# A change to a kernel

A Trainium2 kernel in raw Bass. Each change is traced through the code before it is run; then its result is given, and at the end why.

## The inputs

From the reference program:

~~~python
D_MODEL = 1024
BATCH = 1
SEQ = 256
DEPTH = 2
N_HEADS = 16
N_KV_HEADS = 4
HEAD_DIM = D_MODEL // N_HEADS
GROUP = N_HEADS // N_KV_HEADS
QKV_DIM = (N_HEADS + 2 * N_KV_HEADS) * HEAD_DIM
ROT_DIM = HEAD_DIM // 4
ROPE_THETA = 500000.0
MOBA_BLOCK = 256
MOBA_TOPK = 3
MOBA_QCHUNK = 16
SWA_WINDOW = 128
D_FF = 3584
N_EXPERTS = 8
TOP_K = 2
PLE_DIM = 256
LN_EPS = 1e-5
N_EVEN = (DEPTH + 1) // 2
N_ODD = DEPTH // 2
DN_HEADS = 4
DN_HEAD_DIM = 128
DN_WIDTH = DN_HEADS * DN_HEAD_DIM
DN_CONV = 4
DN_CHUNK = 64
SWA_HEADS = 8
SWA_HEAD_DIM = 64
SWA_WIDTH = SWA_HEADS * SWA_HEAD_DIM
DILATED_CONFIGS = ((128, 1), (512, 4), (2048, 16))
ATTN_BLOCK = 128
ROPE_DIM = SWA_HEAD_DIM // 4
D_MIX = DN_WIDTH + SWA_WIDTH
IN_SPLITS = (3 * DN_WIDTH, DN_WIDTH, DN_HEADS, DN_HEADS, SWA_WIDTH, SWA_WIDTH, SWA_WIDTH)
IN_WIDTH = sum(IN_SPLITS)
D_FF_2 = 2816
FFN_CONV = 3
NORM_EPS = 1e-6
_drawn_inputs = setup_inputs
def setup_inputs(seed=0):
    out = dict(first_inputs(seed))
    for name, value in second_inputs(seed + 1).items():
        if name != "x":
            out[name + "_2"] = value
    return out
def setup_inputs(seed=0):
    import zlib
    import numpy as np
    out = dict(_drawn_inputs(seed))
    spreads = {}
    factors = {'sinks': 5.671, 'post_ffn_norm_2': 3.32}
    for name, (base, spread) in spreads.items():
        noise = np.random.default_rng([zlib.crc32(name.encode()), seed]).standard_normal(out[name].shape)
        drawn = base * np.exp(spread * noise) if base else spread * noise
        out[name] = __import__('jax').numpy.asarray(drawn.astype(out[name].dtype))
    for name, factor in factors.items():
        out[name] = (out[name] * factor).astype(out[name].dtype)
    return out
~~~

## The kernel

This version passes the check below. Parts that the changes do not touch are left out, as marked.

~~~python
from contextlib import ExitStack
import numpy as np
import concourse.bass as bass
from concourse import mybir
F32R = mybir.dt.float32r
F32 = mybir.dt.float32
I32 = mybir.dt.int32
ALU = mybir.AluOpType
ACT = mybir.ActivationFunctionType
AXX = mybir.AxisListType.X
P = 128
S = 256
# ... lines 13 to 19 left out
NE = 8
UNIT = 2048
WARM_START, WARM_LN, WARM_RMS = 6, 5, 4
RAW = 6
SPLIT = 3
# ... lines 25 to 32 left out
VSLOTS = 2
PUT_AT, GET_AT = 12, 20
# ... lines 35 to 78 left out
    at, cols, n = {}, [], 0
    for name, a in parts.items():
        a = np.asarray(a, dtype=np.float32)
        at[name] = (n, a.shape[1])
# ... lines 83 to 88 left out
class Events:
    def __init__(self, nc, ctx, plan, tag):
        self.nc, self.ctx, self.plan, self.tag = nc, ctx, plan, tag
        self.turn, self.marked, self.seen = None, None, 0
    def new(self, name, step=1):
        return Event(self, name, step)
    def loop(self, turn):
        return Turns(self, turn)
class Turns:
    def __init__(self, events, turn):
        self.events, self.turn = events, turn
    def __enter__(self):
        self.events.turn, self.events.marked = self.turn, {}
    def __exit__(self, *_):
        ev = self.events
# ... lines 104 to 106 left out
        ev.turn = ev.marked = None
class Event:
    counts = False
    def __init__(self, events, name, step):
        self.ev, self.name, self.step, self.n = events, events.tag + name, step, 0
        self.sem = events.ctx.enter_context(events.nc.semaphore(self.name)) if step else None
    def _turns(self):
        per = self.ev.plan.per.get(self.name, 0)
        return self.ev.turn * per if self.ev.turn is not None and per else 0
    def mark(self, *key):
        self.n += self.step or 1
        if self.ev.marked is not None:
            self.ev.marked[self] = self.ev.marked.get(self, 0) + (self.step or 1)
            self.ev.plan.in_loop.add((self.name, key))
        self.ev.plan.value[self.name, key] = self.n
        return self.sem, self.step
    def at(self, *key):
        value = self.ev.plan.value
        v = value[self.name, key] if self.ev.plan.counted else value.get((self.name, key), 1)
        if self.counts:
            self.ev.seen = max(self.ev.seen, v + (self.ev.turn is None and (self.name, key) in self.ev.plan.in_loop)
                               * (NE - 1) * self.ev.plan.per.get(self.name, 0))
        if self.ev.turn is not None:
            return self.sem, v + self._turns()
        if (self.name, key) in self.ev.plan.in_loop:
            v += (NE - 1) * self.ev.plan.per.get(self.name, 0)
        return self.sem, v
    def last(self):
        return self.sem, self.n + self._turns()
class Groups(Event):
    counts = True
class Free(Event):
    def opened(self, groups):
# ... lines 140 to 143 left out
        if self.ev.marked is not None:
# ... lines 145 to 147 left out
    def mark(self, *key):
        use = 1
        for before, n in self.ev.plan.opens.get(self.name, ()):
            if before < self.ev.seen:
                use = max(use, n)
        self.ev.plan.value[self.name, key] = use
        if self.ev.marked is not None:
            self.ev.plan.in_loop.add((self.name, key))
        return self.sem, 1
def build_program(nc, A, plan, debug=None):
    cst_np, cst_at = constants()
    NC = cst_np.shape[1]
    with ExitStack() as ctx:
        def sb(name, shape, dt=F32):
            return ctx.enter_context(nc.sbuf_tensor(name, shape, dt))
        raw = sb("raw", [P, RAW, UNIT])
        w_hi = sb("w_hi", [P, SPLIT, UNIT], F32R)
        w_lo = sb("w_lo", [P, SPLIT, UNIT], F32R)
        cst = sb("cst", [P, NC])
        X = sb("X", [P, NT, DM])
        R = sb("R", [P, NT, DM])
        xT = [sb(f"xT_{part}", [P, KC, S], F32R) for part in ("hi", "lo")]
        aT = [sb(f"aT_{part}", [P, KC, S], F32R) for part in ("hi", "lo")]
# ... lines 171 to 180 left out
        def carve(start, shapes):
# ... lines 182 to 191 left out
            assert at <= ARENA, at
# ... lines 193 to 231 left out
        def C(name, a=0, b=None):
            at, n = cst_at[name]
            return cst[:, at + a:at + (n if b is None else b)]
# ... lines 235 to 273 left out
        wr_s = [sb(f"wr_{part}", [P, KC, NE], F32R) for part in ("hi", "lo")]
# ... lines 275 to 279 left out
        def events(tag):
# ... lines 281 to 284 left out
            E.groups = Groups(ev, "groups", 1)
# ... lines 286 to 288 left out
            E.loaded = [ev.new(f"loaded{s}", 16) for s in range(RAW)]
            E.hi = ev.new("hi_ready")
            E.lo = ev.new("lo_ready")
            E.put = ev.new("ye_stored", 16)
            return E
        M = events("")
        V = events("ovf_")
        for event in V.free + [V.groups]:
            event.n = 1
        ev = M.ev
# ... lines 299 to 319 left out
        def turn_before(event, *key):
            sem, v = event.at(*key)
            return sem, v - plan.per.get(event.name, 0)
# ... lines 323 to 325 left out
            for L in range(4):
                if L < 2:
                    yield from [(("qkv", L, i), "wu_qkv", (L, i)) for i in (4, 5, 0, 1, 2, 3)]
                    yield from [(("wo", L, i), "wu_o", (L, i)) for i in (0, 2, 1, 3)]
                else:
                    yield from [(("in", L, i), "wu_in", (L - 2, i)) for i in (6, 7, 2, 3, 0, 1, 4, 5, *range(8, 14))]
                    yield from [(("wo", L, i), "wu_out", (L - 2, i)) for i in (0, 2, 1, 3)]
                if L == 1:
                    yield (("experts",), None, None)
                else:
                    n = FFN_STEPS[L]
                    gu, dw, pre = ("wu_ffn_gu", "wu_ffn_d", ()) if L == 0 else ("wu_up", "wu_down", (L - 2,))
                    for s in range(n):
                        yield (("gu", L, s, 0), gu, pre + (s, 0))
                        yield (("gu", L, s, 1), gu, pre + (s, 1))
                        if 0 < s < n - 2:
                            yield (("dn", L, s - 1), dw, pre + (s - 1,))
                    for s in range(n - 3, n):
                        yield (("dn", L, s), dw, pre + (s,))
                if L < 2:
                    yield from [(("pg", L, i), "wu_pg", (L, i)) for i in range(3)]
                    yield (("pp", L), "wu_pp", (L,))
                    yield (("pg", L, 3), "wu_pg", (L, 3))
        def expert_order():
            def gu(f):
                return [(("gu", f, h, i), ("wu_eg", "wu_eu")[h], (f, i)) for h in range(2) for i in range(2)]
            def down(f):
                return [(("dn", f, i), "wu_ed", (f, i)) for i in range(2)]
            out = gu(0)
            for f in range(EXP_STEPS):
                if f + 1 < EXP_STEPS:
                    out += gu(f + 1)
                if f:
                    out += down(f - 1)
# ... lines 360 to 366 stand in the diff
                expert_base = n
                n += NE * len(EXPERT)
            else:
                unit_at[key] = n
                n += 1
        whole = {unit_at["pp", L] for L in range(2)}
        last_read = plan.value.setdefault("last_read", {})
        after = expert_base + NE * TURN
        def split_no(i):
            return i - sum(1 for w in whole if w < i)
        def place(i):
            return split_no(i) % SPLIT
        def key_of(i):
# ... lines 380 to 387 stand in the diff
            return raw[:, slot, :]
        def index(key, base=None):
            return unit_at[key] if base is None else base + order.index(key)
        order = [k for k, _, _ in EXPERT]
        def unit(E, pe, key, base=None):
            i = index(key, base)
            pe.wait_ge(*E.lo.at("unit", key_of(i)))
            return w_hi[:, place(i), :], w_lo[:, place(i), :]
        def released(E, i, *key):
            last_read[E.ev.tag, i] = key
        def reader(E, i):
            if E is M and expert_base <= i < after:
                i = expert_base + (i - expert_base) % TURN
            return E.groups.at(*last_read.get((E.ev.tag, i), ("none",)))
        def split_hi(E, ac, i):
            src = wait_loaded(E, ac, i)
            back = i - SPLIT - (1 if any(i - SPLIT <= w < i for w in whole) else 0)
            if E is V and i < SPLIT:
                ac.wait_ge(E.groups.sem, 1 + E.ev.turn * plan.per.get("ovf_groups", 0))
            elif back >= 0:
                ac.wait_ge(*reader(E, back))
# ... lines 409 to 415 stand in the diff
            if i in whole and E is M:
                return
            j = i + SPLIT
            if E is V and j >= TURN:
                return
            if E is M and base is None and i < expert_base <= j:
                return
            if E is M:
                j += sum(1 for w in whole if i < w <= j)
                if j in whole:
                    j += 1
            if j < n_units:
                split(E, eng, j)
        n_units = n
        block = ctx.enter_context(nc.Block())
        @block.sync
        def _(sp):
            def overflow_loads():
                sp.wait_ge(*flag_done.at())
                r = sp.value_load(flag_i[0:1, 0:1], min_val=0, max_val=1)
                with sp.If(r > 0):
                    sp.wait_ge(*M.put.at("last"))
                    sp.dma_start(yg_own[0, P:S, :], moe["ye"]).then_inc(*V.put.mark("first"))
                    for i in range(after, after + RAW):
                        wait_loaded(M, sp, i)
                    with sp.Fori(0, NE) as e:
                        with V.ev.loop(e):
                            sp.wait_ge(V.groups.sem, e * plan.per.get("ovf_groups", 0) + 1)
# ... lines 444 to 456 stand in the diff
            for key, arr, idx in stream_order():
                if key == ("experts",):
                    with sp.Fori(0, NE) as e:
# ... lines 460 to 477 stand in the diff
                    sp.dma_start(yg[NE * S:NE * S + P, :], moe["ye"]).then_inc(*M.put.mark("last"))
                    overflow_loads()
                    for t in range(NT):
                        sp.wait_ge(*high_in[t].at(t))
                i = unit_at[key]
                if i >= RAW:
                    old = i - RAW
# ... lines 485 to 492 stand in the diff
            sp.wait_ge(*stored.last())
        @block.gpsimd
        def _(gp):
            def load(*loads):
                for dst, src, key in loads:
                    gp.dma_start(dst, src).then_inc(*params.mark())
                for dst, src, key in loads:
                    plan.value[params.name, key] = params.n
            def load_vec(v):
                s = v % VSLOTS
                if v >= VSLOTS:
                    old = v - VSLOTS
                    if old >= 8:
                        gp.wait_ge(*x_ready.at(2, "mix" if old == 8 else "ffn", 1))
                    elif old % 2 == 0:
                        gp.wait_ge(*vec_used.at(old))
                    else:
                        gp.wait_ge(*x_ready.at(old // 4, "mix" if old % 4 == 1 else "ffn", 1))
                gp.dma_start(vec[:, s, :], A["vecs"][v]).then_inc(*vecs[s].mark())
            def load_mask(n):
                gp.dma_start(msk[:, :], A["masks"][n]).then_inc(*mask_in.mark())
            def load_both():
                gp.wait_ge(*params.last())
                for L in (2, 3):
                    load((wba[:, L - 2, :, :], A["wba"][L - 2], ("wba", L)), (cw[:, L - 2, :, :], A["cw"][L - 2], ("cw", L)),
                         (prew[:, L - 2, :, :], A["prew"][L - 2], ("prew", L)))
            def load_layer(L):
                gp.wait_ge(*params.last())
                load((fcw[:, :, :], A["fcw"][L - 2], ("fcw", L)), (onorm[:, :], A["onorm"][L - 2], ("onorm", L)))
            gp.dma_start(cst[:, :], A["cst"]).then_inc(*consts.mark())
            load((pos_i[:, :], A["positions"], ("pos",)), (sinks, A["sinks"], ("sinks",)))
            load_mask(0)
            gp.wait_ge(*params.last())
            load((X[:, :, :], A["x"].rearrange("(t p) d -> p t d", p=P), ("X",)),
                 (alog, A["alog"], ("alog",)), (dtb, A["dtb"], ("dtb",)), (wr[:, :, :], A["wr"], ("wr",)))
            load_vec(0)
            load_vec(1)
            for e in range(NE + 1):
                gp.dma_start(xg[e * S:e * S + P, :], A["x"][0:P, :]).then_inc(*filled.mark())
                gp.dma_start(yg[e * S + P:(e + 1) * S, :], A["x"][P:S, :]).then_inc(*filled.mark())
            gp.dma_start(yg[NE * S:NE * S + P, :], A["x"][0:P, :]).then_inc(*filled.mark())
# ... lines 534 to 544 left out
            def collect():
# ... lines 546 to 549 left out
                with gp.If(r > 0):
                    gp.wait_ge(*V.put.at("own"))
# ... lines 552 to 564 left out
            for L in range(2):
# ... lines 566 to 570 left out
                load((pT, A["pT"][L], ("pT", L)))
# ... lines 572 to 588 left out
            if debug:
                k = 0
                for L, w in debug["dump"]:
                    gp.wait_ge(*x_ready.at(L, w, 1))
                    gp.dma_start(A["dbg"][k].rearrange("(t p) d -> p t d", p=P), X[:, :, :]).then_inc(*stored.mark("dbg", k))
                    k += 1
        @block.tensor
        def _(pe):
            def open_bank(E, b):
                before, n = E.free[b].opened(E.groups)
                if before:
                    pe.wait_ge(E.free[b].sem, n)
                return bank[b]
            def turn_tile(stage, t, ready, scaled=False):
                pe.wait_ge(*ready(t))
                for g in range(2):
                    o = open_bank(M, turn_bank(stage, t, g))
                    for c in range(4):
                        dst, src = o[:, c * P:(c + 1) * P], X[:, t, (4 * g + c) * P:(4 * g + c + 1) * P]
                        if scaled:
                            mm = nc.tensor.matmul(dst, src, diag[:, t, :], start=True, stop=True)
                        else:
                            mm = nc.tensor.transpose(dst, src, ident)
# ... lines 612 to 618 left out
            def keep_warm(n, b):
                if M.free[b].n:
                    pe.wait_ge(M.free[b].sem, M.free[b].n)
# ... lines 622 to 628 left out
            def part(name, L, units, n, lhs, b0, i, t):
                key = (units, L, 2 * n + i)
                u = unit(M, pe, key)
# ... lines 632 to 635 left out
                last = (name, L, n, t) if i else ("unit",) + key
# ... lines 637 to 640 left out
            def features(o, key_a, key_b, cols, name_a, names_b, units=range(2), stage=None):
                for i, key in ((i, (key_a, key_b)[i]) for i in units):
# ... lines 643 to 645 left out
                    u = unit(M, pe, key)
# ... lines 647 to 779 left out
            def dense_ffn(L):
                n = FFN_STEPS[L]
                def gate_up(s):
                    o = [open_bank(M, 4 + 2 * (s % 2) + half) for half in range(2)]
                    features(o, ("gu", L, s, 0), ("gu", L, s, 1), lambda half, m: half * 256 + m * P,
                             ("unit", "gu", L, s, 0), [("gu", L, s, 0), ("gu", L, s, 1)],
                             stage=None if s else (L, "mix"))
                def down(s, tiles=range(NT)):
                    d = unit(M, pe, ("dn", L, s))
# ... lines 789 to 828 left out
                nc.tensor.matmul(o[:, 0:NE], C("before"), memb[:, 0, :], start=True, stop=True)
                nc.tensor.matmul(o[:, NE:2 * NE], ones, memb[:, 0, :], start=True, stop=False)
                nc.tensor.matmul(o[:, NE:2 * NE], C("before"), memb[:, 1, :], start=False, stop=True)
# ... lines 832 to 853 left out
            def experts(E, tag, base):
                if E is V:
                    gather(E, tag, "own")
                    gathered(E, tag, "own")
                def gate_up(f):
                    for half in range(2):
                        o = open_bank(E, 4 + 2 * (f % 2) + half)
                        for i in range(2):
                            key = ("gu", f, half, i)
                            u = unit(E, pe, key, base)
# ... lines 864 to 866 left out
                            name = (tag, "unit") + key if i == 0 else (tag, "gu", f, half)
                            mm.then_inc(*E.groups.mark(*name))
                            released(E, index(key, base), *name)
                def turn(f):
# ... lines 871 to 875 left out
                def down(f):
                    o = [open_bank(E, nb) if f == 0 else bank[nb] for nb in range(2)]
                    for i in range(2):
                        key = ("dn", f, i)
                        d = unit(E, pe, key, base)
# ... lines 881 to 888 left out
                        name = (tag, "unit") + key if i == 0 else (tag, "dn", f)
# ... lines 890 to 892 left out
                for f in range(EXP_STEPS):
                    if f + 1 < EXP_STEPS:
                        gate_up(f + 1)
                    turn(f)
                    if f:
                        down(f - 1)
                    if E is M and f == EXP_STEPS - 1:
                        turn_tokens()
                down(EXP_STEPS - 1)
                if E is M:
                    gathered(E, tag, "next")
            def delta(L):
# ... lines 905 to 912 left out
                def lengths(name, src, b):
                    o = open_bank(M, b)
                    for t in range(NT):
                        for h in range(DN_H):
                            c = t * DN_H + h
                            mm = nc.tensor.matmul(o[:, c:c + 1], src[:, h, t * P:(t + 1) * P], ones[:, 0:1], start=True, stop=True)
                    mm.then_inc(*M.groups.mark(name, L))
                def project(nb, b0, units=range(2)):
                    features([bank[b0 + j] for j in range(2)], ("in", L, 2 * nb), ("in", L, 2 * nb + 1),
                             lambda j, m: (2 * j + m) * P, ("unit", "in", L, 2 * nb),
# ... lines 923 to 1081 left out
                tile_ready(stage, 1, (0,))
                gate(0, 0, 1)
                tile_ready(stage, 1, (1,))
                gate(0, 1, 1)
                gate(1, 0, 0)
                gate(1, 1, 0)
                gate(1, 0, 1)
                if L == 0:
                    turn_tile((1, "in"), 0, lambda t: x_ready.at(0, "ple", t))
                gate(1, 1, 1)
            for L in range(2):
                if L == 0:
                    pe.wait_ge(*consts.at())
                    keep_warm(WARM_START, 6)
                    pe.wait_ge(*xs_ready.at("first"))
                mixer(L)
                turn_tile((L, "mix"), 0, lambda t: x_ready.at(L, "mix", t))
                keep_warm(WARM_LN, 6)
                turn_tile((L, "mix"), 1, lambda t: x_ready.at(L, "mix", t))
                if L == 0:
                    dense_ffn(0)
                else:
                    router()
                    gather(M, "moe", "first")
                    pe.wait_ge(*flag_done.at())
                    r = pe.value_load(flag_i[0:1, 0:1], min_val=0, max_val=1)
                    gathered(M, "moe", "first")
                    with pe.Fori(0, NE) as e:
                        with ev.loop(e):
                            experts(M, "moe", expert_base)
                    with pe.If(r > 0):
                        with pe.Fori(0, NE) as e:
                            with V.ev.loop(e):
                                experts(V, "ovf", 0)
                        for h in range(2):
# ... lines 1117 to 1123 stand in the diff
                    turn_tile((L, which), t, lambda t: prenorm.at(L, which, t), True)
                def gate_part(i, t):
                    tile_ready((L, "in"), t, (i,))
                    part("in", L, "in", 3, xT, 4, i, t)
                enter("in", 0)
                gate_part(0, 0)
                enter("in", 1)
                gate_part(1, 0)
                gate_part(0, 1)
                gate_part(1, 1)
                delta(L)
                local_attention(L)
                enter("mix", 0)
                keep_warm(WARM_RMS, turn_bank((L, "mix"), 1, 0))
                enter("mix", 1)
                dense_ffn(L)
        @block.scalar
        def _(ac):
            def wait_self(E=M):
                ac.wait_ge(*E.act.last())
            def walk(*key):
                ahead(M, split_hi, ac, key)
            def copy_T(stage, L, t):
                for g in range(2):
                    b = turn_bank(stage, t, g)
                    if L < 2:
                        ac.wait_ge(*M.groups.at("tx", stage, t, g))
                        src = bank[b][:, :].rearrange("p (c n) -> p c n", n=P)
                    else:
                        ac.wait_ge(*M.free[b].at("xT", stage, t, g))
                        src = turned_in[:, 2 * t + g, :, :]
                    nc.scalar.copy(xT[0][:, 4 * g:4 * g + 4, t * P:(t + 1) * P], src) \
                        .then_inc(*M.act.mark("xT", stage, t, g))
            def block_out(name, L, n, b0, dst, scale=1.0, tiles=range(NT)):
                for t in tiles:
# ... lines 1159 to 1161 left out
            def copy_heads(L, key, banks, dst):
                for t in range(NT):
                    ac.wait_ge(*M.groups.at("qkT", L, t, key))
                    nc.scalar.copy(dst[:, :, t * P:(t + 1) * P], bank[banks + t][:, :].rearrange("p (c n) -> p c n", n=P)) \
# ... lines 1166 to 1181 left out
            def turned(L, p):
                for e in range(2):
# ... lines 1184 to 1186 left out
                    nc.scalar.copy(att["pt"][:, e, :], bank[6 + e][:, 0:384]).then_inc(*M.free[6 + e].mark("pt", L, 2 * p + e))
            def heads_out(L, p, out0):
                ac.wait_ge(*M.groups.at("pv", L, p))
                nc.scalar.copy(aT[0][:, out0 + p, :], bank[2 + p % 2][:, 0:S]).then_inc(*M.act.mark("aT", L, p))
# ... lines 1191 to 1218 left out
            def local_attention(L):
                copy_heads(L, 0, 4, local_qT)
                copy_heads(L, "k", 6, local_kT)
                for t in range(NT):
                    ac.wait_ge(*M.groups.at("oT", L, t))
                    nc.scalar.copy(aT[0][:, 0:4, t * P:(t + 1) * P], bank[t][:, :].rearrange("p (c n) -> p c n", n=P)) \
# ... lines 1225 to 1241 left out
            def root(L, which, t, src, scale, eps):
                ac.wait_ge(*stats.at(L, which, t))
                nc.scalar.activation(sd[:, t:t + 1], src, ACT.Sqrt, bias=eps, scale=scale).then_inc(*rooted.mark(L, which, t))
# ... lines 1245 to 1265 left out
            def dense_act(L):
                n = FFN_STEPS[L]
                for s in range(n):
                    b = 4 + 2 * (s % 2)
                    walk("gu", L, s, 0)
                    if L == 0:
# ... lines 1272 to 1279 left out
                        continue
# ... lines 1281 to 1299 left out
            def gathered(E, tag, which):
                for g in range(2):
                    ac.wait_ge(*E.groups.at(tag, which, "ga", g))
                    nc.scalar.copy(xe[0][:, 4 * g:4 * g + 4, :], bank[2 + g][:, :].rearrange("p (c n) -> p c n", n=P)) \
                        .then_inc(*E.act.mark(tag, which, "xe", g))
            def experts(E, tag, base):
                def walk(*key):
                    ahead(E, split_hi, ac, key, base)
                if E is V:
                    for i in range(SPLIT):
# ... lines 1310 to 1324 left out
                def turned(f):
# ... lines 1326 to 1328 left out
                    nc.scalar.copy(hTe[0][:, f % 2, :], bank[2 + f % 2][:, :]).then_inc(*E.act.mark(tag, "hTe", f))
# ... lines 1330 to 1333 left out
                for f in range(EXP_STEPS):
# ... lines 1335 to 1339 left out
                    if E is M and f == EXP_STEPS - 1:
# ... lines 1341 to 1343 left out
                ac.wait_ge(*(M.put.at("before") if E is M else turn_before(V.put, "own")))
                for h in range(2):
                    nc.scalar.copy(moe["ye"][:, h * 512:(h + 1) * 512], bank[h][:, :]).then_inc(*E.free[h].mark(tag, "ye", h))
                walk("dn", EXP_STEPS - 1, 1)
            def delta(L):
# ... lines 1349 to 1368 left out
                nc.scalar.copy(dn["baT"], bank[6][0:16, 0:S]).then_inc(*M.free[6].mark("ba", L))
# ... lines 1370 to 1375 left out
                nc.scalar.activation(eb[:, :, DN_H:8], eb[:, :, DN_H:8], ACT.Ln, bias=1.0).then_inc(*M.act.mark("sp", L))
# ... lines 1377 to 1415 left out
                for n in range(1, LEVELS):
                    if n == LEVELS - 1:
                        block_out("in", L, 5, 6, qk2[:, :, 512:1024])
                    for t in range(NT):
                        mine = slice(t * DN_H, (t + 1) * DN_H)
                        ac.wait_ge(*M.groups.at("lv", L, n, "X", t))
                        nc.scalar.copy(dn["Xl"][:, mine, :], bank[t][:, :].rearrange("p (h n) -> p h n", n=P)) \
                            .then_inc(*M.free[t].mark("lv", L, n, "X", t))
                        if n > 1:
                            ac.wait_ge(*M.groups.at("lv", L, n - 1, "DT", t))
                            nc.scalar.copy(dn["DT"][:, mine, :], bank[4 + t][:, :].rearrange("p (h n) -> p h n", n=P)) \
# ... lines 1427 to 1431 left out
                nc.scalar.copy(dn["u"][:, 0:DN_H, :].rearrange("p a b -> p (a b)"), bank[0][:, :]).then_inc(*M.free[0].mark("u", L, 0))
                ac.wait_ge(*M.groups.at("u", L, 1))
                nc.scalar.copy(dn["u"][:, DN_H:, :].rearrange("p a b -> p (a b)"), bank[1][:, :]).then_inc(*M.free[1].mark("u", L, 1))
                ac.wait_ge(*M.groups.at("wT", L))
                nc.scalar.copy(dn["wT"].rearrange("p a b -> p (a b)"), bank[4][:, :]).then_inc(*M.free[4].mark("wT", L))
                ac.wait_ge(*M.groups.at("state", L))
                nc.scalar.copy(dn["state"].rearrange("p a b -> p (a b)"), bank[5][:, :]).then_inc(*M.free[5].mark("state", L))
# ... lines 1439 to 1446 left out
            M.ev.seen = V.ev.seen = 0
            ac.wait_ge(*first_x.at())
            nc.scalar.copy(xT[0][:, :, :], Rf.rearrange("p (c n) -> p c n", n=S)).then_inc(*M.act.mark("xT", "first"))
            for i in range(SPLIT):
# ... lines 1451 to 1457 left out
            for L in range(2):
# ... lines 1459 to 1470 left out
                copy_T((L, "mix"), L, 1)
                if L == 0:
                    dense_act(0)
                    want_root()
                    norm_root(L, "ffn", 0)
                    walk("dn", L, FFN_STEPS[L] - 2)
                    walk("dn", L, FFN_STEPS[L] - 1)
                    norm_root(L, "ffn", 1)
                    copy_T((L, "ffn"), L, 0)
                    copy_T((L, "ffn"), L, 1)
                else:
                    ac.wait_ge(*params.at("wr"))
                    nc.scalar.copy(wr_s[0][:, :, :], wr[:, :, :]).then_inc(*M.act.mark("wr"))
                    for i in range(2):
                        split_hi(M, ac, expert_base + i)
                    ac.wait_ge(*M.groups.at("router"))
                    nc.scalar.copy(moe["lgT"][0:NE, :], bank[0][0:NE, 0:S]).then_inc(*M.free[0].mark("router"))
                    for t in range(NT):
                        ac.wait_ge(*x_ready.at(L, "mix", t))
                        ins = nc.scalar.activation(R[:, t, :], X[:, t, :], ACT.Copy, scale=ALPHA)
                    ins.then_inc(*M.act.mark("scaled"))
                    ac.wait_ge(*decided.at("m"))
                    nc.scalar.activation(w2, w2, ACT.Exp).then_inc(*M.act.mark("w2"))
                    for i in range(2, SPLIT):
                        split_hi(M, ac, expert_base + i)
                    gathered(M, "moe", "first")
                    with ac.Fori(0, NE) as e:
                        with ev.loop(e):
                            experts(M, "moe", expert_base)
                    ac.wait_ge(*flag_done.at())
                    r = ac.value_load(flag_i[0:1, 0:1], min_val=0, max_val=1)
                    with ac.If(r > 0):
                        with ac.Fori(0, NE) as e:
                            with V.ev.loop(e):
# ... lines 1505 to 1513 stand in the diff
                    copy_T((L, "ffn"), L, 0)
                    norm_root(L, "ffn", 1)
                    copy_T((L, "ffn"), L, 1)
                def sigmoid(nb, t):
                    ac.wait_ge(*M.groups.at("pg", L, nb, t))
                    nc.scalar.activation(att["sg"][:, 2 * nb + t, :], bank[2 * nb + t][:, :], ACT.Sigmoid) \
                        .then_inc(*M.free[2 * nb + t].mark("pg", L, nb, t))
                sigmoid(0, 0)
                walk("pg", L, 0)
                sigmoid(0, 1)
                walk("pg", L, 1)
                sigmoid(1, 0)
                walk("pg", L, 2)
                if L == 0:
                    copy_T((1, "in"), 1, 0)
                else:
                    squares_of(2, "in", 0, x_ready.at(1, "ple", 0))
                sigmoid(1, 1)
            for L in range(2, 4):
                if L == 2:
                    want_root()
                    root_of(L, "in", 0)
                    sum_squares(L, "in", 1, x_ready.at(1, "ple", 1))
                    copy_T((L, "in"), L, 0)
                    ac.wait_ge(*params.at("prew", 3))
                    nc.scalar.copy(wba_s[:, :, :, 0:8], wba[:, :, :, :]).then_inc(*M.act.mark("wba"))
                    walk("pg", 1, 3)
                    copy_T((L, "in"), L, 1)
                delta(L)
                local_attention(L)
                walk("wo", L, 0)
                want_root()
                half_squares(L, "mix", 0, wo_halves)
                walk("wo", L, 2)
# ... lines 1548 to 1568 left out
        def _(ve):
# ... lines 1570 to 1579 left out
            def rest_T(stage, L, t, parts=range(2)):
                for g in parts:
# ... lines 1582 to 1587 left out
                    if L < 2:
                        V_.tensor_tensor(dst, bank[b][:, :].rearrange("p (c n) -> p c n", n=P), hi, ALU.subtract) \
                            .then_inc(*M.free[b].mark("xT", stage, t, g))
                    else:
                        V_.tensor_tensor(dst, turned_in[:, 2 * t + g, :, :], hi, ALU.subtract) \
                            .then_inc(*xs_ready.mark(stage, t, g))
            def vec_row(v):
                s = v % VSLOTS
                ve.wait_ge(vecs[s].sem, 16 * (v // VSLOTS + 1))
                return vec[:, s, :]
            def rope(L, blocks, h0, h1, cos, sin, tiles=range(NT)):
                n_h = h1 - h0
                for t in tiles:
# ... lines 1601 to 1611 left out
                    step(V_.tensor_tensor(x1, tm[0], tm[1], ALU.subtract))
# ... lines 1613 to 1620 left out
            def scores(L, p):
                i, b = p % 2, 4 * (1 - p % 2)
                if p == 0:
                    ve.wait_ge(mask_in.sem, 16 * (L + 1 if L < 2 else 2 * L))
# ... lines 1625 to 1649 left out
            def heads_rest(L, p, out0):
                ve.wait_ge(*M.groups.at("pv", L, p))
                ve.wait_ge(*M.act.at("aT", L, p))
                V_.tensor_tensor(aT[1][:, out0 + p, :], bank[2 + p % 2][:, 0:S], aT[0][:, out0 + p, :].bitcast(F32), ALU.subtract) \
# ... lines 1654 to 1676 left out
            def local_attention(L):
                for t in range(NT):
                    ve.wait_ge(*M.groups.at("oT", L, t))
                    ve.wait_ge(*M.act.at("oT", L, t))
                    V_.tensor_tensor(aT[1][:, 0:4, t * P:(t + 1) * P], bank[t][:, :].rearrange("p (c n) -> p c n", n=P),
                                     aT[0][:, 0:4, t * P:(t + 1) * P].bitcast(F32), ALU.subtract) \
# ... lines 1683 to 1696 left out
            def norm_tile(L, which, v, t, take):
# ... lines 1698 to 1704 left out
                ins = V_.scalar_tensor_tensor(R[:, t, :], R[:, t, :], mv[:, t, 0:1], g, ALU.subtract, ALU.mult)
# ... lines 1706 to 1714 left out
            def post_products(L, which, v, t, halves):
                w = vec_row(v)
                for name, th, nb, b, key in halves:
                    if th != t:
                        continue
# ... lines 1720 to 1749 left out
            def dense_dve(L):
                n = FFN_STEPS[L]
                for s in range(n):
                    b = 4 + 2 * (s % 2)
                    walk("gu", L, s, 0)
                    if L == 0:
# ... lines 1756 to 1765 left out
                        continue
# ... lines 1767 to 1790 left out
            def split_hidden(L, s):
# ... lines 1792 to 1795 left out
                V_.tensor_tensor(hT[1][:, s % 2, :, :], h, hT[0][:, s % 2, :, :].bitcast(F32), ALU.subtract) \
                    .then_inc(*hidden.mark(L, s))
            ranks = bank[6][:, 0:2 * NE].rearrange("p (a b) -> p a b", b=NE)
            def route():
# ... lines 1800 to 1815 left out
                V_.tensor_tensor(w2, top2[:, :, 1], top2[:, :, 0], ALU.subtract).then_inc(*decided.mark("m"))
# ... lines 1817 to 1821 left out
            def rows_and_gates():
# ... lines 1823 to 1839 left out
                chain(V_.tensor_tensor(wlo, w2, w1, ALU.subtract))
                chain(V_.tensor_tensor(swap, swap, wlo, ALU.mult))
                step(V_.tensor_tensor(wlo, w1, swap, ALU.add))
                V_.tensor_tensor(whi, w2, swap, ALU.subtract).then_inc(*y_rows_ready.mark())
# ... lines 1844 to 1850 left out
            def rest_x(E, tag, which):
                for g in range(2):
                    ve.wait_ge(*E.groups.at(tag, which, "ga", g))
                    ve.wait_ge(*E.act.at(tag, which, "xe", g))
                    V_.tensor_tensor(xe[1][:, 4 * g:4 * g + 4, :], bank[2 + g][:, :].rearrange("p (c n) -> p c n", n=P),
                                     xe[0][:, 4 * g:4 * g + 4, :].bitcast(F32), ALU.subtract) \
                        .then_inc(*E.free[2 + g].mark(tag, which, "xe", g))
            def experts(E, tag, base, e, tile):
                def walk(*key):
                    ahead(E, split_lo, ve, key, base)
                if E is V:
                    select(E, tag, "own", e, tile)
                    for i in range(SPLIT):
# ... lines 1864 to 1878 left out
                def rest_h(f):
                    ve.wait_ge(*E.groups.at(tag, "tr", f))
                    ve.wait_ge(*E.act.at(tag, "hTe", f))
                    V_.tensor_tensor(hTe[1][:, f % 2, :], bank[2 + f % 2][:, :], hTe[0][:, f % 2, :].bitcast(F32), ALU.subtract) \
                        .then_inc(*E.free[2 + f % 2].mark(tag, "hTe", f))
                hidden_of(0)
                for f in range(EXP_STEPS):
# ... lines 1886 to 1891 left out
                    if E is M and f == EXP_STEPS - 1:
# ... lines 1893 to 1895 left out
            def delta(L):
# ... lines 1897 to 1910 left out
                def spread(dst, src, key):
                    V_.tensor_copy(dst, src.rearrange("p a b -> p (a b)").unsqueeze(2).to_broadcast([P, N_DN, P])) \
# ... lines 1913 to 1926 left out
                ve.wait_ge(*M.act.at("sp", L))
# ... lines 1928 to 1942 left out
                ve.wait_ge(mask_in.sem, 16 * (2 * L - 1))
# ... lines 1944 to 2009 left out
                for t in range(NT):
                    ve.wait_ge(*inverse.at(L, 0, "LT", t))
                    step(V_.tensor_tensor(dn["DT"][:, half[t], :], idb, dn["LT"][:, half[t], :], ALU.subtract))
                for t in range(NT):
                    ve.wait_ge(*M.groups.at("lv", L, 0, "X", t))
                    V_.tensor_tensor(dn["D"][:, half[t], :], idb, bank[t][:, :].rearrange("p (h n) -> p h n", n=P), ALU.subtract) \
# ... lines 2016 to 2019 left out
                for n in range(1, LEVELS):
# ... lines 2021 to 2023 left out
                    for t in range(NT):
# ... lines 2025 to 2028 left out
                        V_.tensor_tensor(dst, dst, bank[b + t][:, :].rearrange("p (h n) -> p h n", n=P), ALU.subtract) \
# ... lines 2030 to 2056 left out
                V_.tensor_tensor(dn["vn"].rearrange("p a b -> p (a b)"), dn["u"][:, DN_H:, :].rearrange("p a b -> p (a b)"),
                                 bank[1][:, :], ALU.subtract).then_inc(*M.free[1].mark("ws", L))
# ... lines 2059 to 2077 left out
            M.ev.seen = V.ev.seen = 0
            ve.wait_ge(*M.act.at("xT", "first"))
            V_.tensor_tensor(xT[1][:, :, :], Rf.rearrange("p (c n) -> p c n", n=S), xT[0][:, :, :].bitcast(F32), ALU.subtract) \
                .then_inc(*xs_ready.mark("first"))
            for i in range(SPLIT):
# ... lines 2083 to 2102 left out
            chain(V_.tensor_tensor(ang, ang, rnd, ALU.subtract))
# ... lines 2104 to 2107 left out
            for L in range(2):
# ... lines 2109 to 2131 left out
                walk("wo", L, 3)
                if L == 1:
                    ve.wait_ge(*M.act.at("wr"))
                    V_.tensor_tensor(wr_s[1][:, :, :], wr[:, :, :], wr_s[0][:, :, :].bitcast(F32), ALU.subtract).then_inc(*wsmall.mark("wr"))
                if L == 0:
                    dense_dve(0)
                    for t in range(NT):
                        norm_tile(L, "ffn", 4 * L + 2, t, take_y)
                    rest_T((L, "ffn"), L, 0)
                    walk("dn", 0, FFN_STEPS[0] - 2)
                    rest_T((L, "ffn"), L, 1)
                    walk("dn", 0, FFN_STEPS[0] - 1)
                else:
                    for i in range(2):
                        split_lo(M, ve, expert_base + i)
                    route()
                    select(M, "moe", "first", 0, 0)
                    rows_and_gates()
                    for i in range(2, SPLIT):
                        split_lo(M, ve, expert_base + i)
                    rest_x(M, "moe", "first")
                    step(V_.memset(moe["ye"], 0.0), M, "moe", "zeroed")
                    with ve.Fori(0, NE) as e:
                        with ev.loop(e):
                            experts(M, "moe", expert_base, e, 0)
                    ve.wait_ge(*M.free[1].at("moe", "ye", 1))
                    ve.wait_ge(*flag_done.at())
                    r = ve.value_load(flag_i[0:1, 0:1], min_val=0, max_val=1)
                    with ve.If(r > 0):
                        for n, event in enumerate(V.free + [V.groups]):
                            V_.memset(tick[:, n:n + 1], 0.0).then_inc(event.sem, 1)
                        with ve.Fori(0, NE) as e:
                            with V.ev.loop(e):
                                experts(V, "ovf", 0, e, 1)
# ... lines 2166 to 2172 stand in the diff
                        ve.wait_ge(*low_added.at(t))
                        cols = slice(nb * 512, (nb + 1) * 512)
                        chain(V_.scalar_tensor_tensor(R[:, t, cols], moe["y"][:, 1, t, cols], whi[:, t:t + 1], R[:, t, cols],
                                                      ALU.mult, ALU.add))
                    for t in range(NT):
                        norm_tile(L, "ffn", 4 * L + 2, t, take_rows)
                        rest_T((L, "ffn"), L, t)
                def gated_by(nb, t):
                    ve.wait_ge(*M.free[2 * nb + t].at("pg", L, nb, t))
                    ve.wait_ge(*M.groups.at("pp", L, nb, t))
                    V_.tensor_tensor(att["sg"][:, 2 * nb + t, :], att["sg"][:, 2 * nb + t, :], bank[4 + 2 * nb + t][:, :], ALU.mult) \
                        .then_inc(*M.free[4 + 2 * nb + t].mark("pp", L, nb, t))
                    ve.wait_ge(*M.free[4 + 2 * nb + t].at("pp", L, nb, t))
                    x = X[:, t, nb * 512:(nb + 1) * 512]
                    ins = V_.tensor_tensor(x, x, att["sg"][:, 2 * nb + t, :], ALU.add)
                    if nb:
                        ins.then_inc(*x_ready.mark(L, "ple", t))
                    else:
                        step(ins)
                gated_by(0, 0)
                walk("pg", L, 0)
                gated_by(0, 1)
                walk("pg", L, 1)
                gated_by(1, 0)
                if L == 0:
                    rest_T((1, "in"), 1, 0)
                gated_by(1, 1)
            def enter_mix(L):
                pre_turned(L, "mix", 0)
                pre_scale(L, "mix", "pre", 1)
                rest_T((L, "mix"), L, 0)
                pre_turned(L, "mix", 1)
                rest_T((L, "mix"), L, 1)
            for L in range(2, 4):
                if L == 2:
# ... lines 2208 to 2215 left out
                    V_.tensor_tensor(wba_s[:, :, :, 8:16], wba[:, :, :, :], wba_s[:, :, :, 0:8].bitcast(F32), ALU.subtract) \
# ... lines 2217 to 2246 left out
def layout(a):
# ... lines 2248 to 2292 left out
    for name, src in (("wu_eg", "w_exp_gate"), ("wu_eu", "w_exp_up")):
        out[name] = natural(np32(src)[0]).reshape(NE, EXP_STEPS, 2, P, UNIT)
# ... lines 2295 to 2329 left out
~~~

## The check

Each version is built for the chip and then run in the instruction-level simulator with its race detector on. The run must end, and the outputs must be finite and agree with the reference within bounds. A version can fail by a data race, a semaphore race, a deadlock, NaN or inf, wrong values, a read of memory that it has not written, or a refusal by the build. The simulator fills memory that was never written with NaN and refuses most reads of bytes that still belong to an earlier tile.

## Change 1, to the kernel above

~~~diff
--- before.py
+++ after.py
@@ -360,7 +360,7 @@
             return out + down(EXP_STEPS - 1)
         EXPERT = expert_order()
         TURN = len(EXPERT)
-        assert TURN % RAW == 0 and TURN % SPLIT == 0
+        assert TURN % RAW == 0 and TURN % SPLIT == 0 and RAW % 2 == 0
         unit_at, n = {}, 0
         for key, arr, idx in stream_order():
             if key == ("experts",):
@@ -380,8 +380,15 @@
             if i >= after and i - after < SPLIT:
                 return expert_base + TURN + i - after
             return i
+        def slot_of(i):
+            return (i + expert_base) % RAW
         def wait_loaded(E, eng, i):
-            slot, n = i % RAW, 16 * (i // RAW + 1)
+            slot, n = slot_of(i), 16 * (i // RAW + 1)
+            if E is M and i >= expert_base and (i - expert_base) % 2:
+                if i < after + 2:
+                    eng.wait_ge(E.loaded[slot - 1].sem, 16 * ((i - 1) // RAW + 1) + (E.ev.turn * (16 * TURN // RAW) if E.ev.turn is not None else 0))
+                    return raw[:, slot, :]
+                n -= 16 * (NE * TURN // RAW + (slot == slot_of(after + 1)))
             if E.ev.turn is not None:
                 n = n + E.ev.turn * (16 * TURN // RAW)
             eng.wait_ge(E.loaded[slot].sem, n)
@@ -409,7 +416,7 @@
             nc.scalar.copy(w_hi[:, place(i), :], src).then_inc(*E.hi.mark("unit", i))
         def split_lo(E, ve, i):
             ve.wait_ge(*E.hi.at("unit", i))
-            nc.vector.tensor_tensor(w_lo[:, place(i), :], raw[:, i % RAW, :], w_hi[:, place(i), :].bitcast(F32), ALU.subtract) \
+            nc.vector.tensor_tensor(w_lo[:, place(i), :], raw[:, slot_of(i), :], w_hi[:, place(i), :].bitcast(F32), ALU.subtract) \
                 .then_inc(*E.lo.mark("unit", i))
         def ahead(E, split, eng, key, base=None):
             i = index(key, base)
@@ -444,13 +451,13 @@
                             for j, (ekey, earr, eidx) in enumerate(EXPERT):
                                 if j >= RAW:
                                     sp.wait_ge(*V.lo.at("unit", j - RAW))
-                                sp.dma_start(raw[:, j % RAW, :], A[earr][e, eidx[0], eidx[1]]) \
-                                    .then_inc(*V.loaded[j % RAW].mark())
+                                sp.dma_start(raw[:, slot_of(j), :], A[earr][e, eidx[0], eidx[1]]) \
+                                    .then_inc(*V.loaded[slot_of(j)].mark())
                             sp.wait_ge(*V.free[1].at("ovf", "ye", 1))
                             sp.dma_start(yg_own[e, P:S, :], moe["ye"]).then_inc(*V.put.mark("own"))
                     for i, (arr, idx) in zip(range(after, after + RAW), again):
-                        sp.dma_start(raw[:, i % RAW, :], A[arr][idx] if len(idx) > 1 else A[arr][idx[0]]) \
-                            .then_inc(*V.loaded[i % RAW].mark("again"))
+                        sp.dma_start(raw[:, slot_of(i), :], A[arr][idx] if len(idx) > 1 else A[arr][idx[0]]) \
+                            .then_inc(*V.loaded[slot_of(i)].mark("again"))
                     sp.wait_ge(*V.lo.at("again", SPLIT - 1))
             again = [(arr, idx) for key, arr, idx in stream_order() if arr and after <= unit_at[key] < after + RAW]
             sp.dma_start(Rf, A["xT"].rearrange("p c n -> p (c n)")).then_inc(*first_x.mark())
@@ -460,18 +467,21 @@
                         with ev.loop(e):
                             for j, (ekey, earr, eidx) in enumerate(EXPERT):
                                 i = expert_base + j
-                                if j == PUT_AT:
+                                if j % 2:
+                                    continue
+                                if j == PUT_AT - PUT_AT % 2:
                                     sp.wait_ge(*M.dve.at("moe", "zeroed"))
                                     sp.wait_ge(*turn_before(M.free[1], "moe", "ye", 1))
                                     sp.dma_start(yg_before[e, 0:P, :], moe["ye"]).then_inc(*M.put.mark("before"))
-                                if j == GET_AT:
+                                if j == GET_AT - GET_AT % 2:
                                     sp.wait_ge(*xg_put.at("all"))
                                     sp.wait_ge(*turn_before(M.groups, "moe", "next", "ga", 1))
                                     sp.dma_start(moe["xt"], xg_next[e, 0:P, :]).then_inc(*xt_in.mark("next"))
-                                sem, v = M.lo.at("unit", expert_base + (j - RAW) % TURN)
+                                sem, v = M.lo.at("unit", expert_base + (j + 1 - RAW) % TURN)
                                 sp.wait_ge(sem, v - plan.per.get("lo_ready", 0) if j < RAW else v)
-                                sp.dma_start(raw[:, i % RAW, :], A[earr][e, eidx[0], eidx[1]]) \
-                                    .then_inc(*M.loaded[i % RAW].mark())
+                                assert EXPERT[j + 1] == (EXPERT[j][0][:-1] + (1,), earr, (eidx[0], 1)) and eidx[1] == 0
+                                sp.dma_start(raw[:, slot_of(i):slot_of(i) + 2, :], A[earr][e, eidx[0], :, :, :].rearrange("i p n -> p i n")) \
+                                    .then_inc(*M.loaded[slot_of(i)].mark())
                     continue
                 if unit_at[key] == after + RAW:
                     sp.wait_ge(*M.free[1].at("moe", "ye", 1))
@@ -485,8 +495,15 @@
                     if expert_base <= old < after:
                         old = expert_base + (old - expert_base) % TURN
                     sp.wait_ge(*(reader(M, old) if old in whole else M.lo.at("unit", key_of(old))))
+                if i == after + 1:
+                    continue
+                if i == after:
+                    sp.wait_ge(*M.lo.at("unit", expert_base + (old + 1 - expert_base) % TURN))
+                    sp.dma_start(raw[:, slot_of(i):slot_of(i) + 2, :], A[arr][idx[0], 0:2, :, :].rearrange("i p n -> p i n")) \
+                        .then_inc(*M.loaded[slot_of(i)].mark())
+                    continue
                 src = A[arr][idx] if len(idx) > 1 else A[arr][idx[0]]
-                sp.dma_start(raw[:, i % RAW, :], src).then_inc(*M.loaded[i % RAW].mark())
+                sp.dma_start(raw[:, slot_of(i), :], src).then_inc(*M.loaded[slot_of(i)].mark())
             for t in range(NT):
                 sp.wait_ge(*x_ready.at(3, "ffn", t))
                 sp.dma_start(A["out"][t * P:(t + 1) * P, :], X[:, t, :]).then_inc(*stored.mark(t))
@@ -1117,7 +1134,7 @@
                             pe.wait_ge(*V.free[h].at("ovf", "ye", h))
                         pe.wait_ge(*V.lo.at("again", SPLIT - 1))
                         for i in range(after, after + RAW):
-                            pe.wait_ge(*V.loaded[i % RAW].at("again"))
+                            pe.wait_ge(*V.loaded[slot_of(i)].at("again"))
                 embedding_gate(L)
             for L in range(2, 4):
                 def enter(which, t):
@@ -1505,9 +1522,9 @@
                                 experts(V, "ovf", 0)
                         ac.wait_ge(*V.groups.at("ovf", "dn", EXP_STEPS - 1))
                         for i in range(after, after + RAW):
-                            ac.wait_ge(*V.loaded[i % RAW].at("again"))
+                            ac.wait_ge(*V.loaded[slot_of(i)].at("again"))
                         for i in range(SPLIT):
-                            nc.scalar.copy(w_hi[:, place(after + i), :], raw[:, (after + i) % RAW, :]) \
+                            nc.scalar.copy(w_hi[:, place(after + i), :], raw[:, slot_of(after + i), :]) \
                                 .then_inc(*V.hi.mark("again", i))
                     want_root()
                     norm_root(L, "ffn", 0)
@@ -2166,7 +2183,7 @@
                         for i in range(SPLIT):
                             u = after + i
                             ve.wait_ge(*V.hi.at("again", i))
-                            V_.tensor_tensor(w_lo[:, place(u), :], raw[:, u % RAW, :], w_hi[:, place(u), :].bitcast(F32), ALU.subtract) \
+                            V_.tensor_tensor(w_lo[:, place(u), :], raw[:, slot_of(u), :], w_hi[:, place(u), :].bitcast(F32), ALU.subtract) \
                                 .then_inc(*V.lo.mark("again", i))
                     def take_rows(t, nb):
                         ve.wait_ge(*high_in[t].at(t))
~~~

### Trace

1. The hunks in order.
 - The TURN assert gains `RAW % 2 == 0`.
 - `slot_of(i) = (i + expert_base) % RAW` is new. `wait_loaded` gains an odd-unit branch for M.
 - `split_lo` reads `raw` at `slot_of(i)`.
 - The overflow loads and the "again" reloads move to `slot_of`.
 - The expert loop skips odd `j` and loads two units per DMA into slots `s:s+2`, with one increment on `loaded[s]` and one wait on `lo` of `j + 1 - RAW`.
 - The tail stream loads `after` and `after + 1` as a pair, and skips `after + 1`.
 - PE, ACT and DVE overflow code uses `slot_of`.

2. Sizes. `wu_eg` is `(NE, EXP_STEPS, 2, P, UNIT)`. With D_FF = 3584 one expert holds 1024*3584 = 3670016 values, and 2*128*2048 = 524288, so EXP_STEPS = 7. Each step gives 4 gu units and 2 dn units, so TURN = 42; 42 is divisible by 6 and 3, and RAW = 6 is even. The assert holds. A turn loads 7 units per slot; eight turns give 56 per slot.

3. Can a pair run past slot 5 or wrap? For unit expert_base + j the slot is (2*expert_base + j) % 6, which is even for even j whatever the parity of expert_base. So s is 0, 2 or 4 and `s:s+2` stays inside RAW. `after - expert_base` = 336 is even and divisible by 6, so `after` also has an even slot. Closed.

4. Do single-unit counts survive the shift? Slot s receives units of one residue mod 6, one in each block of six, so unit i is number `i // RAW + 1` of its slot. `slot_of` only renames slots; i and i - 6 still share one. The value 16*(i//6+1) stays right for units before the experts.

5. Pair counts in the loop. Even j still marks `loaded[s]` once per unit, 7 times a turn, and ACT waits with `E.ev.turn * (16 * TURN // RAW)` = 112 per turn. Odd i in [expert_base, after+2) waits on `loaded[slot - 1]` with `(i - 1) // RAW + 1`, the increment of the pair's even member. First trip, i = expert_base + 1: the same number as unit expert_base. End of a turn: the look-ahead reaches i = expert_base + 42, 43, 44. Unit 43 waits for the mark of 42, which is next turn's pair 0. In turn 7 these three are `after`, `after+1`, `after+2`. The first two are a pair, marked on `loaded[slot_of(after)]`; the third is even and has its own load and mark. That fits.

6. Counts after the experts. Odd slots miss 56 marks, and the slot of `after+1` misses one more. The code subtracts `16 * (NE * TURN // RAW + (slot == slot_of(after + 1)))`, that is 896 or 912, only for odd i ≥ after+2. For i = after+3: 56 missed, 896 subtracted. For i = after+7, the next unit in the slot of `after+1`: 57 missed, 912 subtracted. Even slots lost no mark, because the pair at `after` marks its even slot. A value one step high or low would hang or race; neither appears.

7. Are both slots free when a pair is written? The wait is `M.lo.at("unit", expert_base + (j + 1 - RAW) % TURN)`. At j = 6 it is unit 1, whose value is the pre-loop mark plus 42 per turn. At j = 20 it is unit 15. At j = 40 it is unit 35. At j = 0 it is unit 37 less `per`: 39 splits of units 3..41 plus 3 of 42..44 give per = 42, so in turn 0 the value is that of unit expert_base - 5, with no whole unit between, and in turn e it is turn e-1's unit 37. The units overwritten are j-6 and j-5. DVE's `lo` marks count up in the split order, so the value for j-5 includes j-6's mark when units are split in order; the walk lines inside the expert step are left out, but `ahead` takes i + SPLIT and each place is reused in turn. ACT's read of the raw unit precedes `lo`, since `split_lo` waits for `hi`. No access to raw by PE exists in this range.

8. Does asking for j-5 rather than j-6 close a cycle? `lo` of j-5 needs its load, made with the pair (j-6, j-5), and PE's release of j-8. Neither needs unit j or later. At a turn's end ACT splits unit 44, i.e. j = 2 of the next turn, whose load needs `lo` of 39; 39 needs PE's release of 36. At j = 12 SP waits for the previous turn's `ye` copy as before, since PUT_AT and GET_AT are even and are reached by even j. No circle forms.

9. The tail. For i = after, old = after-6 becomes expert_base + 36; the generic wait takes its `lo`, and the added wait takes expert_base + 37. Outside the loop `at` adds 7*per, so the last turn is meant. `after + 1` repeats a wait and continues. Units after and after+1 are pg (1,0) and (1,1): the stream yields pg 0..2 first after the experts, so `A[arr][idx[0], 0:2, :, :]` holds exactly those. Unit after+6 waits for `lo` through `key_of(after)` = expert_base + 42.

10. Is the data right in each half? `gu` lists i = 0, 1 inside each h and `down` lists i = 0, 1, so even j always has i = 0 and j+1 the same array and f; the assert checks this. The source [2, P, UNIT] rearranged to p i n matches `raw[:, s:s+2, :]` of [P, 2, UNIT]. On the SBUF side the partition is dim 0, the order the Trainium skill's DMA page requires, and the last dim is contiguous.

11. Is a pair complete at one count? The skill's DMA page says the full 16 means all data landed. Both halves are one DMA with one +16, and inside the loop the next DMA on that semaphore follows `lo` of j+1, hence after both ACT waits. Two DMAs are not in flight on one loaded semaphore.

12. Overflow. V has its own `ovf_` semaphores and loads singly: slot, mark and `wait_loaded(V, ...)` all use `slot_of(j)`, and the odd branch asks for `E is M`. Before it, `wait_loaded(M, sp, i)` for after..after+5 takes `loaded[slot-1]` for after+1 and the reduced count for after+3 and after+5. The "again" reload marks six slots and every reader uses `slot_of`. No printed `% RAW` index of raw remains; the reader of the whole unit pp is left out, and `wait_loaded` returns its slot.

13. Weighing. The riskiest access is the write to the odd half `s+1` in the loop, since only one semaphore guards two slots; `M.lo.at("unit", expert_base + (j + 1 - RAW) % TURN)` covers it, and the counts after the loop balance at 56 and 57. Residual doubt lies in left-out walk lines and the pp read. The forecast is a pass.

Verdict before the run: it passes the check (chance of passing: 89 in 100).

### Result

The version passed the check. It also gave the right result on a Trainium2 chip.

## Why change 1 passed

A near version failed with a data race:

~~~text
RaceCondition: Single-core race (core 0)
READ(raw) without proper synchronization with prior op WRITE(raw) that updates loaded3 to 192, but this READ only waited on loaded3 >= 176. The prior op is SDMA packets on HWDGE queue of SP (qSPDynamicHW) engines 0,1,2,3,4,5,6,7,8,9,10,11,12,13,14,15 (#253 on engine 0).
Prior Instruction I-325 :  SP DMACopy wait:S[lo_ready]>=398 out=[dt.float32@raw_set+6144:[[12288, 128], [1, 2048]]] in=[dt.float32@in_wu_pg_set+1310720:[[2048, 128], [1, 2048]]] queue=qSPDynamicHW mode=Copy oob_is_err=True cce_op=AluOpType.bypass single_packet=False ant_dge_precooked=True  update:S[loaded3]+=16
[cut]
~~~

From that version to this one:

~~~diff
--- before.py
+++ after.py
@@ -386,8 +386,8 @@
             slot, n = slot_of(i), 16 * (i // RAW + 1)
             if E is M and i >= expert_base and (i - expert_base) % 2:
-                if i < after:
+                if i < after + 2:
                     eng.wait_ge(E.loaded[slot - 1].sem, 16 * ((i - 1) // RAW + 1) + (E.ev.turn * (16 * TURN // RAW) if E.ev.turn is not None else 0))
                     return raw[:, slot, :]
-                n -= 16 * NE * TURN // RAW
+                n -= 16 * (NE * TURN // RAW + (slot == slot_of(after + 1)))
             if E.ev.turn is not None:
                 n = n + E.ev.turn * (16 * TURN // RAW)
@@ -496,4 +496,11 @@
                         old = expert_base + (old - expert_base) % TURN
                     sp.wait_ge(*(reader(M, old) if old in whole else M.lo.at("unit", key_of(old))))
+                if i == after + 1:
+                    continue
+                if i == after:
+                    sp.wait_ge(*M.lo.at("unit", expert_base + (old + 1 - expert_base) % TURN))
+                    sp.dma_start(raw[:, slot_of(i):slot_of(i) + 2, :], A[arr][idx[0], 0:2, :, :].rearrange("i p n -> p i n")) \
+                        .then_inc(*M.loaded[slot_of(i)].mark())
+                    continue
                 src = A[arr][idx] if len(idx) > 1 else A[arr][idx[0]]
                 sp.dma_start(raw[:, slot_of(i), :], src).then_inc(*M.loaded[slot_of(i)].mark())
~~~

The easiest place to break is the look-ahead at the end of the expert loop. A turn has 42 units, but `ahead` splits up to `expert_base + 44`. The same instruction for index `expert_base + 43` reads the next expert's odd unit in turns 0 to 6, and unit `after + 1` in turn 7. Being odd, it waits for its load only on `E.loaded[slot - 1]`; in this kernel whatever fills that slot travels in its even neighbour's DMA on every turn, so that wait covers it.

In the near version the tail stream loaded `after + 1` alone. The message shows this: the write at `raw_set+6144` is slot 3 (3 * 2048), and source offset 1310720 is 5 * 262144, the pg unit (1, 1). That DMA raises `loaded3` to 192, while the read had only the earlier `loaded3 >= 176`. The message does not name the reading instruction; it is likely the last turn's split of that unit.

Here the branch `if i == after:` loads both units with one increment on the even slot, and `after + 1` is skipped. Outside the loop `i < after + 2` takes the same wait, and `(slot == slot_of(after + 1))` subtracts the one further missing mark.

The deciding rule, that a read must be ordered after the DMA that wrote its bytes, here by a wait for that DMA's increment, comes from the message. The DMA page of the Trainium skill agrees: the full 16 means all data landed.

The trace in hindsight. Step 5 decided it: it followed the look-ahead into turn 7, where `expert_base + 43` becomes `after + 1`, and found that unit in the pair marked on the even slot. Step 6 recounts correctly: 56 missed marks make 896, and 57 make 912. Step 7's `per` of 42 and step 9's units 36 and 37 also recount.

Steps 7 and 12 leaned on left-out lines: the order of DVE's walk inside the expert step, and the reader of pp. The passing run found no race or hang in what it executed; it does not show whether the overflow branch was taken. Step 13 named the loop's odd half as riskiest, while the near version failed at the tail pair that step 5 had closed.

To carry over. When loads are paired under one semaphore inside a loop whose readers look ahead past the turn, check that in the last turn the odd units after the loop that the look-ahead reaches are loaded and counted in the same pairs, and that later waits on the unmarked slots drop every missing mark.
